# A change to a kernel

A Trainium2 kernel in raw Bass. Each change is traced through the code before it is run; then its result is given, and at the end why.

## The inputs

From the reference program:

~~~python
D_MODEL = 1024
BATCH = 1
SEQ = 512
DEPTH = 1
CHUNK = 64
EPS = 1e-6
GMLP_BLOCK = 128
GMLP_GROUPS = 4
GMLP_GROUP_DIM = 128
GMLP_WIDTH = GMLP_GROUPS * GMLP_GROUP_DIM
HG_HEADS = 8
HG_DK = 128
HG_DV = D_MODEL // HG_HEADS
HG_WIDTH = HG_HEADS * HG_DK
HG_VWIDTH = HG_HEADS * HG_DV
N_BRANCH = 2
D_FF = 4 * D_MODEL
IN_SPLITS = (GMLP_WIDTH, GMLP_WIDTH, HG_WIDTH, HG_WIDTH, HG_VWIDTH, HG_VWIDTH, D_MODEL, D_MODEL)
IN_COLS = sum(IN_SPLITS)
DEPTH_2 = 2
N_EVEN = (DEPTH_2 + 1) // 2
N_ODD = DEPTH_2 // 2
D_FF_2 = 2816
N_MOD = 9
ATT_HEADS = 4
ATT_QK_DIM = 64
ATT_V_DIM = 2 * ATT_QK_DIM
QK_COLS = ATT_HEADS * 2 * ATT_QK_DIM
ATT_WIDTH = ATT_HEADS * ATT_V_DIM
Q_BLOCK = 128
POOL_WINDOWS = (2, 4, 8, 16)
POOL_GROUPS = len(POOL_WINDOWS)
POOL_WIDTH = D_MODEL // 2
POOL_GROUP_DIM = POOL_WIDTH // POOL_GROUPS
AB_IN_WIDTH = 2 * QK_COLS + ATT_WIDTH + POOL_WIDTH
MIX_WIDTH = ATT_WIDTH + POOL_WIDTH
CONV_WIDTH = D_MODEL
CONV_K = 3
_drawn_inputs = setup_inputs
def setup_inputs(seed=0):
    out = dict(first_inputs(seed))
    for name, value in second_inputs(seed + 1).items():
        if name != "x":
            out[name + "_2"] = value
    return out
def setup_inputs(seed=0):
    import zlib
    import numpy as np
    out = dict(_drawn_inputs(seed))
    spreads = {}
    factors = {'gmlp_ln_g': 2.988,
     'gmlp_ln_b': 7.623,
     'hg_norm_g': 2.676,
     'qk_norm_g_2': 8.0,
     'lambda_q1_2': 64.0,
     'lambda_k1_2': 200.0,
     'lambda_q2_2': 4.299,
     'lambda_k2_2': 2.82,
     'subln_g_2': 2.913}
    for name, (base, spread) in spreads.items():
        noise = np.random.default_rng([zlib.crc32(name.encode()), seed]).standard_normal(out[name].shape)
        drawn = base * np.exp(spread * noise) if base else spread * noise
        out[name] = __import__('jax').numpy.asarray(drawn.astype(out[name].dtype))
    for name, factor in factors.items():
        out[name] = (out[name] * factor).astype(out[name].dtype)
    return out
~~~

## The kernel

This version passes the check below. Parts that the changes do not touch are left out, as marked.

~~~python
from contextlib import ExitStack
import concourse.bass as bass
from concourse import mybir
F32 = mybir.dt.float32
F32R = mybir.dt.float32r
I32 = mybir.dt.int32
U8 = mybir.dt.uint8
ALU = mybir.AluOpType
ACT = mybir.ActivationFunctionType
AX = mybir.AxisListType
ds = bass.ds
P = 128
EPS = 1e-6
class Steps:
    def __init__(self, sem, names, reps=1, base=0):
        self.sem, self.names, self.base, self.per = sem, list(names), base, len(names)
        assert len(set(self.names)) == self.per
        self.end = base + reps * self.per
        self.place = {n: k for k, n in enumerate(self.names)}
        self.cursor = 0
    def one(self, name):
        assert self.names[self.cursor % self.per] == name, (name, self.names[self.cursor % self.per])
        self.cursor += 1
        return 1
    def after(self, name, i=0):
        k = self.base + self.place[name] + 1
        return k + i * self.per if isinstance(i, int) else i * self.per + k
    def before(self, i=0):
        return self.base + i * self.per if isinstance(i, int) else i * self.per + self.base
# ... lines 30 to 37 left out
):
    _, S, D = x.shape
    DK = D // P
    NT = S // P
    PAN = 2 * P
    UNIT = DK * PAN
    GW = gmlp_ln_g.shape[1]
# ... lines 45 to 47 left out
    PAIRS = D // PAN
# ... lines 49 to 65 left out
    GROUPS = []
# ... lines 67 to 70 left out
    U_FFN = {}
    U_AB = U_ABO = U_C = U_CO = 0
    for l in range(2):
        for j in range(2):
# ... lines 75 to 79 left out
            for g, n in enumerate(GROUPS):
                U_FFN[l, j, g] = u
# ... lines 82 to 87 stand in the diff
        def sb(name, shape, dt, offset=None):
            size = {F32: 4, F32R: 4, I32: 4, U8: 1}[dt]
            for n in shape[1:]:
                size *= n
            if offset is None:
# ... lines 93 to 95 left out
        def sem(name):
            return ctx.enter_context(nc.semaphore(name))
        xT = sb("xT", [P, DK, S], F32)
        w_raw = sb("w_raw", [P, 2, UNIT], F32)
        w_hi = sb("w_hi", [P, 2, UNIT], F32R)
        w_lo = sb("w_lo", [P, 2, UNIT], F32R)
        a_hi = sb("a_hi", [P, DK, S], F32R)
        a_lo = sb("a_lo", [P, DK, S], F32R)
# ... lines 104 to 106 left out
        sq = sb("sq", [P, 2, S], F32)
        stats = sb("stats", [P, 2, S], F32)
        ssq, rstd = stats[:, 0, :], stats[:, 1, :]
        nt_place = cursor[0]
        nt = sb("nt", [P, 2, S], F32)
        ev = sb("ev", [P, 2, 2 * S], F32)
        hid = sb("hid", [P, 2 * S], F32)
# ... lines 114 to 129 left out
        small = sb("small", [P, 64], F32)
# ... lines 131 to 134 left out
        def ar(name, shape, dt, kb):
            return sb(name, shape, dt, arena + int(kb * KB))
# ... lines 137 to 140 left out
        b_hi = ar("b_hi", [P, DK, S], F32R, 48)
        b_lo = ar("b_lo", [P, DK, S], F32R, 64)
# ... lines 143 to 159 left out
        def level_scores(v):
            if v >= LAST:
                both = pm[:, :, 0:2 * DIAG].rearrange("p b (t n) -> p b t n", n=DIAG)
                return both[:, :, :, 0:P] if v == LV else both[:, :, :, P:DIAG]
            return pm[:, (v + 2) % 4, :].rearrange("p (t n) -> p t n", n=P // 2)
        DIAG = P + P // 2
# ... lines 166 to 177 left out
        gu = ar("gu", [P, GW // P, S], F32, 48)
# ... lines 179 to 198 left out
        out_ones_r = ar("out_ones_r", [P, P], F32R, 46)
        half_ones_r = ar("half_ones_r", [P, P], F32R, 47.5)
# ... lines 201 to 206 stand in the diff
        pm = ctx.enter_context(nc.psum_tensor("pm", [P, 4, S], F32))
        raw_landed = [sem("raw_landed0"), sem("raw_landed1")]
        hi_done = sem("weight_hi_act")
        lo_done = sem("weight_lo_dve")
        chunk_done = sem("chunk_done")
        out_taken = [sem("out_taken0"), sem("out_taken1")]
# ... lines 213 to 224 left out
        s_n_act, s_n_dve, s_n_pe = sem("norm_act"), sem("norm_dve"), sem("norm_pe")
# ... lines 226 to 233 left out
        s_mods = sem("mods")
        s_win = sem("windows_pool")
# ... lines 236 to 241 stand in the diff
                        + ["vec", "b0", "b1", "c1", "c2", "c3"])
        pre_pool = Steps(s_pre_pool, [f"add{j}{half}" for half in "ab" for j in (0, 2)])
        pre_act = Steps(s_pre_act, ["ec"])
        NORMS = ["mix", "ffn", "00", "01", "02", "10", "11", "12"]
        rows = [nt[:, 0, :], nt[:, 1, :], ev[:, 0, 0:S], ev[:, 0, S:2 * S], ev[:, 1, 0:S], ev[:, 1, S:2 * S],
                hid[:, 0:S], hid[:, S:2 * S]]
        TAIL = ["ffn", "00", "01", "02", "10", "11", "12"]
        H = [slice(0, S // 2), slice(S // 2, S)]
        tail_pe, tail_dve = Steps(s_tail_pe, TAIL), Steps(s_tail_dve, TAIL)
        norm_act, norm_dve, norm_pe = {}, {}, {}
# ... lines 252 to 291 left out
        hg_dve = Steps(s_h_dve, lv_names + ["kd0", "kd1", f"cp{LV}", f"cp{LAST}", "QQ0", "QQ1", "QQ2", "KD", "sql", "y1", "y2", "yl"],
                       reps=PAIRS, base=1)
# ... lines 294 to 302 left out
        ff_dve = Steps(s_f_dve, [f"{n}{v}" for v in range(4) for n in ("hid", "lo")], reps=FFG, base=1)
# ... lines 304 to 309 left out
        ffn_act, ffn_dve = {}, {}
        ba, bd = 0, 1
        for l in range(2):
            for j in range(2):
                for g, n in enumerate(GROUPS):
# ... lines 315 to 320 stand in the diff
        N_T = len(TILES)
        tile = [f"{h}{i}" for h, i in TILES]
        FILL = [(3, 2), (3, 2), (3, 3), (3, 2), (3, 2), (3, 3), (3, 2), (3, 2), (3, 3),
# ... lines 324 to 370 left out
        cv_act = Steps(s_c_act, ["hi"], reps=PAIRS)
# ... lines 372 to 376 left out
        def norm_cols(name):
            plain = {"mix": C_MIX, "ffn": C_FFN}
            if name in plain:
                return cols[:, plain[name]:plain[name] + DK], zero8[:, :]
            if name == "00":
                return pair_gain[:, :], mod[:, 0, 0:DK]
            l, j = int(name[0]), int(name[1])
            return mgain[:, 3 * l + j, :], mod[:, l, 3 * j * DK:(3 * j + 1) * DK]
# ... lines 385 to 389 left out
        def taken(eng, un, banks=2):
# ... lines 391 to 542 left out
        def _(pe):
            def product(slot, un, kc, hi, lo, wait_k=None, ks=None, between=None):
                pe.wait_ge(lo_done, at(un, 2, 1))
                pe.wait_ge(out_taken[slot], at(un, 1, 2 - slot))
                half_seen = False
                ks = ks or list(range(kc))
                order = [(k, b) for k in ks for b in range(2)]
                if wait_k is None:
                    order = [(k, b) for b in range(2) for k in ks]
                for k, b in order:
                    if between is not None and (k, b) == (ks[0], 1):
                        between()
                    if wait_k is not None and b == 0:
                        wait_k(k)
                    if k >= DK // 2 and not half_seen:
                        half_seen = True
                        pe.wait_ge(lo_done, at(un, 2, 2))
                    wh = w_hi[:, slot, k * PAN + b * P:k * PAN + (b + 1) * P]
                    wl = w_lo[:, slot, k * PAN + b * P:k * PAN + (b + 1) * P]
                    o = po[:, slot, b, :]
                    pe.matmul(o, wh, hi[:, k, :], start=(k == ks[0]), stop=False)
                    pe.matmul(o, wh, lo[:, k, :], start=False, stop=False)
                    mm = pe.matmul(o, wl, hi[:, k, :], start=False, stop=(k == ks[-1]))
                    if k == ks[-1]:
                        mm.then_inc(chunk_done, 1)
# ... lines 568 to 729 left out
                def ahead(j0, j1):
                    for j in range(j0, j1):
                        m = j // 16
                        sixteenth(m % 2, u0 + m, m in tokens, j % 16)
# ... lines 734 to 848 left out
            def last_down(u0, kc, wait_k):
# ... lines 850 to 863 left out
                for b, cols_ in ((0, slice(0, S)), (1, H[0]), (1, H[1])):
# ... lines 865 to 869 left out
                    for k in range(kc):
                        wh = w_hi[:, 1, k * PAN + b * P:k * PAN + (b + 1) * P]
                        wl = w_lo[:, 1, k * PAN + b * P:k * PAN + (b + 1) * P]
# ... lines 873 to 877 left out
                    else:
                        mm.then_inc(chunk_done, 1)
                    if b == 0:
                        turned(2)
# ... lines 882 to 887 stand in the diff
                for g, n in enumerate(GROUPS):
# ... lines 889 to 897 stand in the diff
                    if (l, j) == (1, 1) and g == len(GROUPS) - 1:
                        last_down(u0 + n, n, wait_k)
                        break
                    down(u0 + n, n, wait_k, then if g == len(GROUPS) - 1 else None)
# ... lines 902 to 904 left out
            def head_sum(v):
                if v == 3:
                    pe.wait_ge(s_a_act, at_act.after(f"sq{v}"))
# ... lines 908 to 1144 left out
        def _(act):
            def done(un):
                act.wait_ge(chunk_done, at(un, 2, 2))
            def weight_hi(un, halves=(0, 1), s=0):
                for h in halves:
                    part = slice(h * UNIT // 2, (h + 1) * UNIT // 2)
                    if h == 0:
                        act.wait_ge(raw_landed[s], at(un - s, 8, 16))
                        if not (isinstance(un, int) and un < 2):
                            act.wait_ge(chunk_done, at(un, 2, -2))
                    act.activation(w_hi[:, s, part], w_raw[:, s, part], ACT.Copy).then_inc(hi_done, 1)
# ... lines 1156 to 1485 left out
            def hidden_group(g, last=False):
                for k in range(DK):
                    if k < 4:
# ... lines 1489 to 1493 left out
                        act.wait_ge(s_f_dve, ff_dve.after(f"hid{k}", g))
                        act.activation(b_hi[:, 2 * k:2 * k + 2, :].rearrange("p b n -> p (b n)"), hid[:, :],
                                       ACT.Copy).then_inc(s_f_act, ff_act.one(f"hi{k}"))
                        weight_hi(un + 2, (1,), s=k % 2)
                    elif not last:
                        weight_hi(g * 8 + (U_FF + 2 + k), s=k % 2)
# ... lines 1500 to 1508 stand in the diff
                        act.activation(ev[:, 0, :], po[:, 0, :, :].rearrange("p b n -> p (b n)"), ACT.Silu)\
                            .then_inc(out_taken[0], 2)
                        weight_hi(un + 2, s=0)
                        weight_hi(un + 3, (0,), s=1)
                        act.wait_ge(out_taken[1], un + 4)
                        act.activation(b_hi[:, ds(i * 2, 2), :].rearrange("p b n -> p (b n)"), hid[:, :], ACT.Copy)\
                            .then_inc(s_w_act, ffn_act[l, j, g].one("hi"))
# ... lines 1516 to 1525 left out
            act.activation(ident_r[:, :], ident[:, :], ACT.Copy).then_inc(s_a_act, at_act.one("ir"))
            act.activation(causal_r[:, :], causal[:, :], ACT.Copy).then_inc(s_a_act, at_act.one("cr"))
# ... lines 1528 to 1693 left out
        def _(dve):
            def done(un):
                dve.wait_ge(chunk_done, at(un, 2, 2))
            def weight_lo(un, halves=(0, 1), s=0):
                for h in halves:
                    part = slice(h * UNIT // 2, (h + 1) * UNIT // 2)
                    dve.wait_ge(hi_done, at(un, 2, h + 1))
                    dve.tensor_tensor(w_lo[:, s, part], w_raw[:, s, part], w_hi[:, s, part].bitcast(F32),
                                      ALU.subtract).then_inc(lo_done, 1)
# ... lines 1703 to 1720 left out
            def add_plain(k):
                dve.wait_ge(s_n_act, norm_act["00"].after(f"sq{k}" if k < DK - 1 else "sq7b"))
                if k:
                    dve.wait_ge(s_fin_dve, fin_dve.after(f"p{k - 1}"))
                    ins = dve.tensor_tensor(plain_ssq, plain_ssq, sq[:, k % 2, :], ALU.add)
                else:
                    ins = dve.tensor_copy(plain_ssq, sq[:, 0, :])
                ins.then_inc(s_fin_dve, fin_dve.one(f"p{k}"))
            def add_sixth(name):
                na, nd = norm_act[name], norm_dve[name]
                dve.wait_ge(nd.sem, nd.after(f"add{DK - 3}"))
                for c, step in zip(H, (f"add{DK - 2}", "add6b")):
                    dve.wait_ge(s_n_act, na.after(f"sq{DK - 2}"))
                    if name == "00":
                        ins = dve.scalar_tensor_tensor(ssq[:, c], sq[:, 0, c], square_gain[:, DK - 2:DK - 1], ssq[:, c],
                                                       ALU.mult, ALU.add)
                    else:
                        ins = dve.tensor_tensor(ssq[:, c], ssq[:, c], sq[:, 0, c], ALU.add)
# ... lines 1739 to 1741 left out
            def norm_halves(name, u0, rest):
                na, nd = norm_act[name], norm_dve[name]
                gain, shift = norm_cols(name)
# ... lines 1745 to 1759 left out
                for k in range(DK):
                    if name == "00" and k == 3:
                        add_plain(DK - 1)
                    dve.wait_ge(s_n_act, na.after(f"hi{k}b"))
# ... lines 1764 to 1770 stand in the diff
                    s = (u0 + v) % 2
                    dve.wait_ge(out_taken[s], u0 + v - s + 2)
                    def gated(b, cols_=slice(0, S), s=s, v=v):
                        c = 2 * v + b
                        got = pm[:, 2, cols_] if cols_ is H[1] else po[:, s, b, cols_]
                        if gates is None:
                            return dve.tensor_tensor(xT[:, c, cols_], got, xT[:, c, cols_], ALU.add)
                        return dve.scalar_tensor_tensor(xT[:, c, cols_], got, gates[:, c:c + 1], xT[:, c, cols_],
                                                        ALU.mult, ALU.add)
                    dve.wait_ge(chunk_done, 2 * (u0 + v) + 1)
                    gated(0).then_inc(out_taken[s], 1)
                    if v == 3 and then in TAIL:
                        dve.wait_ge(s_tail_pe, tail_pe.after(then))
                        gated(1, H[0]).then_inc(s_tail_dve, tail_dve.one(then))
                        add_sixth(then)
                        def rest():
                            dve.wait_ge(chunk_done, 2 * (u0 + 3) + 2)
                            gated(1, H[1]).then_inc(out_taken[s], 1)
                        norm_halves(then, u0, rest)
# ... lines 1790 to 1796 stand in the diff
            for s in (s_h_dve, s_m_dve, s_f_dve, s_w_dve):
                dve.sem_inc(s, 1)
            for s in range(2):
                dve.sem_inc(out_taken[s], 2)
            dve.memset(small[:, :], 0.0).then_inc(s_pre_dve, pre_dve.one("zero"))
# ... lines 1802 to 2196 left out
            def last_residual(u0):
# ... lines 2198 to 2208 left out
                for v in range(3):
                    dve.wait_ge(out_taken[v % 2], u0 + v - v % 2 + 2)
                    for b in range(2):
                        dve.wait_ge(chunk_done, 2 * (u0 + v) + 1 + b)
# ... lines 2213 to 2217 left out
                dve.wait_ge(chunk_done, 2 * (u0 + 3) + 1)
# ... lines 2219 to 2221 left out
                added(3, 1, H[0]).then_inc(s_o_dve, out_dve.one("x7a"))
                dve.wait_ge(chunk_done, 2 * (u0 + 3) + 2)
                added(3, 1, H[1]).then_inc(s_o_dve, out_dve.one("x7b"))
# ... lines 2225 to 2230 stand in the diff
                    m0 = U_FFN[l, j, g] - U_FFN[l, j, 0]
                    def pair(i, ada):
                        un = i * 2 + U_FFN[l, j, g]
                        weight_lo(un + 2, s=0)
# ... lines 2235 to 2241 left out
                        dve.wait_ge(s_w_dve, fd.before(i))
# ... lines 2243 to 2245 left out
                        dve.wait_ge(s_w_act, fa.after("hi", i))
                        dve.tensor_tensor(b_lo[:, ds(i * 2, 2), :].rearrange("p b n -> p (b n)"), hid[:, :],
                                          b_hi[:, ds(i * 2, 2), :].rearrange("p b n -> p (b n)").bitcast(F32),
                                          ALU.subtract).then_inc(s_w_dve, fd.one("lo"))
                        weight_lo(un + 3, (1,), s=1)
                        if ada:
                            second_ada(m0 + 2 * i + 1)
# ... lines 2253 to 2258 stand in the diff
                    last = g == len(GROUPS) - 1
                    if (l, j, g) == (0, 0, 0):
                        dve.wait_ge(s_fin_dve, fin_dve.end)
                    if last and (l, j) == (1, 1):
                        last_residual(U_FFN[l, j, g] + n)
                        break
# ... lines 2265 to 2271 stand in the diff
            sum_ada(2 * FFG - 1)
            for k in range(15):
                ins = dve.memset(small[:, 16 + k:17 + k], 1.0 / (k + 1))
            ins.then_inc(s_a_dve, at_dve.one("inv"))
# ... lines 2276 to 2483 left out
~~~

## The check

Each version is built for the chip and then run in the instruction-level simulator with its race detector on. The run must end, and the outputs must be finite and agree with the reference within bounds. A version can fail by a data race, a semaphore race, a deadlock, NaN or inf, wrong values, a read of memory that it has not written, or a refusal by the build. The simulator fills memory that was never written with NaN and refuses most reads of bytes that still belong to an earlier tile.

## Change 1, to the kernel above

~~~diff
--- before.py
+++ after.py
@@ -82,6 +82,18 @@
                 u += n + 4
     U_END = u
     assert U_END % 2 == 0
+    SEVEN = [(0, 1), (1, 0), (1, 1)]
+    PLAIN_PAIRS = 2
+    def seven_from(l, j, g):
+        if (l, j) not in SEVEN:
+            return GROUPS[g] // 2
+        return PLAIN_PAIRS if g == 0 else 0
+    SEVEN_FIRST = {}
+    n_seven = 0
+    for l, j in SEVEN:
+        for g, n in enumerate(GROUPS):
+            SEVEN_FIRST[l, j, g] = n_seven - seven_from(l, j, g)
+            n_seven += n // 2 - seven_from(l, j, g)
     ctx = ExitStack()
     with ctx:
         cursor = [(nc.sbuf_usable_end - nc.sbuf_bytes_remaining + 31) // 32 * 32]
@@ -201,6 +213,40 @@
         def head_squares(buf, v):
             c = (0, 2, 1)[v]
             return buf[:, c:c + 2, :].rearrange("p c n -> p (c n)")
+        QT = S // 2
+        t_hi = ar("t_hi", [P, 3, 4, QT], F32R, 0)
+        t_lo = ar("t_lo", [P, 3, 4, QT], F32R, 12)
+        t_raw = ar("t_raw", [P, 3, 4, QT], F32, 12)
+        x_hi = ar("x_hi", [P, 3, UNIT // 2], F32R, 24)
+        x_lo = ar("x_lo", [P, 3, UNIT // 2], F32R, 36)
+        row_pairs = [nt[:, :, :]] + [b.rearrange("p (two n) -> p two n", two=2) for b in (ev[:, 0, :], ev[:, 1, :], hid[:, :])]
+        t1_raw = sq[:, :, :].rearrange("p a (two n) -> p (a two) n", two=2)
+        def in_ring(batch, main, extra):
+            if batch <= 4:
+                return main[:, (batch - 1) // 2, (batch - 1) % 2 * (UNIT // 2):(batch - 1) % 2 * (UNIT // 2) + UNIT // 2]
+            return extra[:, batch - 5, :]
+        def ring_hi(batch):
+            return in_ring(batch, w_hi, x_hi)
+        def ring_lo(batch):
+            return in_ring(batch, w_lo, x_lo)
+        def raw_block(s, n, k):
+            return w_raw[:, s, :].rearrange("p (k n) -> p k n", n=PAN)[:, 4 * k:4 * k + 4, n * P:(n + 1) * P]
+        def batch_raw(batch):
+            if batch <= 2:
+                return w_raw[:, batch - 1, :].rearrange("p (k n) -> p k n", n=PAN)[:, :, 0:P]
+            if batch == 3:
+                return stats[:, :, :].rearrange("p a n -> p (a n)")
+            return w_raw[:, (batch - 4) % 2, (batch - 4) // 2 * (UNIT // 2):((batch - 4) // 2 + 1) * (UNIT // 2)]
+        def batch_out(buf, batch):
+            return buf.rearrange("p (k n) -> p k n", n=P) if batch <= 2 else buf
+        def sum_block(s):
+            return stats[:, s, :].rearrange("p (k n) -> p k n", n=P)
+        def first_half(s):
+            return po[:, s, 0, 0:QT]
+        def second_half(s):
+            return po[:, s, 0, QT:S]
+        def other_bank(s):
+            return po[:, s, 1, 0:QT]
         cv = ar("cv", [P, 2, S + 2], F32, 0)
         cy = ar("cy", [P, 2, S], F32, 6)
         po = ctx.enter_context(nc.psum_tensor("po", [P, 2, 2, S], F32))
@@ -236,6 +282,9 @@
         s_w_act, s_w_dve = sem("ffn_act"), sem("ffn_dve")
         s_a_act, s_a_dve, s_a_pe = sem("at_act"), sem("at_dve"), sem("at_pe")
         s_c_act, s_c_dve = sem("cv_act"), sem("cv_dve")
+        s_x_act, s_x_dve = sem("blocks_hi_act"), sem("blocks_lo_dve")
+        s_y_act, s_y_dve, s_y_pe = sem("seven_act"), sem("seven_dve"), sem("seven_pe")
+        s_t_act, s_t_dve = sem("token_sums_act"), sem("token_sums_dve")
         s_o_pe, s_o_dve, s_o_act = sem("out_pe"), sem("out_dve"), sem("out_act")
         pre_pe = Steps(s_pre_pe, [f"x{j}{half}" for half in "ab" for j in range(QUADS)] + ["vec", "b0", "b1"])
         pre_dve = Steps(s_pre_dve, ["zero"] + [f"x{j}{half}" for half in "ab" for j in range(QUADS)]
@@ -315,6 +364,14 @@
                     ffn_act[l, j, g] = Steps(s_w_act, ["hi"], reps=n // 2, base=ba)
                     ffn_dve[l, j, g] = Steps(s_w_dve, ["lo"], reps=n // 2, base=bd)
                     ba, bd = ffn_act[l, j, g].end, ffn_dve[l, j, g].end
+        x_act = Steps(s_x_act, [f"hi{b}" for b in range(1, 6)], reps=n_seven)
+        x_dve = Steps(s_x_dve, ["lo1", "s3g", "s2g", "s4g", "s1g", "lo2", "s3u", "s2u", "s4u", "s1u", "lo3", "lo4", "lo5"],
+                      reps=n_seven)
+        y_act = Steps(s_y_act, ["u1g", "u1u", "u2g", "u2u", "u3g", "u3u", "silu21", "silu22", "silu1"], reps=n_seven)
+        y_dve = Steps(s_y_dve, ["c11g", "c11u", "c22g", "c22u", "c12g", "mul21", "mul22", "c12u", "mul1"], reps=n_seven)
+        y_pe = Steps(s_y_pe, ["p1g", "p2g", "p1u", "p2u", "p6g", "p6u", "p7g", "p7u", "p4g", "p4u"], reps=n_seven)
+        t_dve = Steps(s_t_dve, ["step", "r1", "r3", "r2", "r4", "lo2", "lo3", "lo4", "lo1"], reps=len(SEVEN))
+        t_act = Steps(s_t_act, ["hi2", "hi3", "hi4", "hi1"], reps=len(SEVEN))
         TILES = [(h, i) for h in range(3) for i in range(NT)] + [(3, i) for i in reversed(range(NT))]
         def score_bank(n):
             return 2 if n > PAIRED and n % 2 else 0
@@ -882,6 +939,77 @@
                 for h, half in enumerate("ab"):
                     pe.wait_ge(s_o_dve, out_dve.after(f"x7{half}"))
                     chunk_turned(DK - 1, (2 * h, 2 * h + 1)).then_inc(s_o_pe, out_pe.one(f"t3{half}"))
+            def block_product(o, batch, place, hi, lo, start=False):
+                wh, wl = ring_hi(batch), ring_lo(batch)
+                for k in range(4):
+                    if batch <= 3:
+                        c = slice(place * 4 * P + k * P, place * 4 * P + (k + 1) * P)
+                    else:
+                        c = slice(k * PAN + place * P, k * PAN + (place + 1) * P)
+                    pe.matmul(o, wh[:, c], hi[:, k, :], start=(start and k == 0), stop=False, skip_group_check=True)
+                    pe.matmul(o, wh[:, c], lo[:, k, :], start=False, stop=False, skip_group_check=True)
+                    mm = pe.matmul(o, wl[:, c], hi[:, k, :], start=False, stop=(k == 3), skip_group_check=True)
+                return mm
+            b11 = (a_hi[:, 0:4, H[0]], a_lo[:, 0:4, H[0]])
+            b21 = (a_hi[:, 4:8, H[0]], a_lo[:, 4:8, H[0]])
+            b22 = (a_hi[:, 4:8, H[1]], a_lo[:, 4:8, H[1]])
+            t1 = (a_hi[:, 0:4, H[1]], a_lo[:, 0:4, H[1]])
+            t2, t3, t4 = [(t_hi[:, m], t_lo[:, m]) for m in range(3)]
+            def seven_products(l, j, g, i):
+                ug = U_FFN[l, j, g] + 2 * i
+                w = SEVEN_FIRST[l, j, g] + i
+                e = SEVEN.index((l, j))
+                head = i == seven_from(l, j, g)
+                opening = head and g == 0
+                pe.wait_ge(s_x_dve, x_dve.after("lo1", w))
+                if head:
+                    pe.wait_ge(out_taken[0], ug + 2)
+                else:
+                    pe.wait_ge(s_y_act, y_act.after("silu21", w - 1))
+                block_product(first_half(0), 1, 0, *b11, start=True).then_inc(s_y_pe, y_pe.one("p1g"))
+                block_product(second_half(0), 1, 1, *b21).then_inc(s_y_pe, y_pe.one("p2g"))
+                pe.wait_ge(s_x_dve, x_dve.after("lo2", w))
+                if head:
+                    pe.wait_ge(out_taken[1], ug + 2)
+                else:
+                    pe.wait_ge(s_y_dve, y_dve.after("mul21", w - 1))
+                block_product(first_half(1), 2, 0, *b11, start=True).then_inc(s_y_pe, y_pe.one("p1u"))
+                block_product(second_half(1), 2, 1, *b21).then_inc(s_y_pe, y_pe.one("p2u"))
+                pe.wait_ge(s_x_dve, x_dve.after("lo3", w))
+                pe.wait_ge(s_y_dve, y_dve.after("c11g", w))
+                if opening:
+                    pe.wait_ge(s_t_dve, t_dve.after("lo2", e))
+                block_product(first_half(0), 3, 0, *t2).then_inc(s_y_pe, y_pe.one("p6g"))
+                pe.wait_ge(s_x_dve, x_dve.after("lo4", w))
+                if not head:
+                    pe.wait_ge(s_y_dve, y_dve.after("c12g", w - 1))
+                if opening:
+                    pe.wait_ge(s_t_dve, t_dve.after("lo1", e))
+                block_product(other_bank(0), 4, 1, *t1, start=True)
+                pe.wait_ge(s_y_dve, y_dve.after("c11u", w))
+                block_product(first_half(1), 3, 1, *t2).then_inc(s_y_pe, y_pe.one("p6u"))
+                pe.wait_ge(s_y_act, y_act.after("u2g", w))
+                if opening:
+                    pe.wait_ge(s_t_dve, t_dve.after("lo3", e))
+                block_product(first_half(0), 4, 0, *t3).then_inc(s_y_pe, y_pe.one("p7g"))
+                pe.wait_ge(s_x_dve, x_dve.after("lo5", w))
+                if not head:
+                    pe.wait_ge(s_y_dve, y_dve.after("c12u", w - 1))
+                block_product(other_bank(1), 5, 1, *t1, start=True)
+                pe.wait_ge(s_y_act, y_act.after("u2u", w))
+                block_product(first_half(1), 5, 0, *t3).then_inc(s_y_pe, y_pe.one("p7u"))
+                pe.wait_ge(lo_done, 2 * ug + 2)
+                pe.wait_ge(s_y_act, y_act.after("u3g", w))
+                if opening:
+                    pe.wait_ge(s_t_dve, t_dve.after("lo4", e))
+                block_product(first_half(0), 6, 1, *t4).then_inc(s_y_pe, y_pe.one("p4g"))
+                pe.wait_ge(s_y_dve, y_dve.after("c22g", w))
+                block_product(other_bank(0), 6, 0, *b22).then_inc(chunk_done, 2)
+                pe.wait_ge(lo_done, 2 * ug + 4)
+                pe.wait_ge(s_y_act, y_act.after("u3u", w))
+                block_product(first_half(1), 7, 1, *t4).then_inc(s_y_pe, y_pe.one("p4u"))
+                pe.wait_ge(s_y_dve, y_dve.after("c22u", w))
+                block_product(other_bank(1), 7, 0, *b22).then_inc(chunk_done, 2)
             def ffn(l, j):
                 name = f"{l}{2 * j}"
                 then = {(0, 0): "01", (0, 1): "10", (1, 0): "11"}.get((l, j))
@@ -889,9 +1017,16 @@
                     u0 = U_FFN[l, j, g]
                     if g == 0:
                         first_products(u0, name)
-                    with pe.Fori(0 if g else 1, n // 2) as i:
-                        product(0, i * 2 + u0, DK, a_hi, a_lo)
-                        product(1, i * 2 + u0 + 1, DK, a_hi, a_lo)
+                    if (l, j) in SEVEN:
+                        for i in range(1, seven_from(l, j, g)):
+                            product(0, i * 2 + u0, DK, a_hi, a_lo)
+                            product(1, i * 2 + u0 + 1, DK, a_hi, a_lo)
+                        for i in range(seven_from(l, j, g), n // 2):
+                            seven_products(l, j, g, i)
+                    else:
+                        with pe.Fori(0 if g else 1, n // 2) as i:
+                            product(0, i * 2 + u0, DK, a_hi, a_lo)
+                            product(1, i * 2 + u0 + 1, DK, a_hi, a_lo)
                     if name == "00" and g == 2:
                         modulation(FFG + 2)
                     wait_k = lambda k: pe.wait_ge(s_w_dve, ffn_dve[l, j, g].after("lo", k // 2))
@@ -1500,9 +1635,130 @@
             with act.Fori(0, FFG - 1) as g:
                 hidden_group(g)
             hidden_group(FFG - 1, last=True)
+            def block_hi(batch, l, j, g, i):
+                ug = U_FFN[l, j, g] + 2 * i
+                w = SEVEN_FIRST[l, j, g] + i
+                head = i == seven_from(l, j, g)
+                if batch <= 2:
+                    act.wait_ge(raw_landed[batch - 1], 8 * ug + 16)
+                else:
+                    act.wait_ge(s_x_dve, x_dve.after({3: "s2u", 4: "s1g", 5: "s1u", 6: "s4g", 7: "s4u"}[batch], w))
+                if head and batch <= 4:
+                    act.wait_ge(chunk_done, 2 * ug - 2 + 2 * (batch > 2))
+                elif not head and batch <= 5:
+                    act.wait_ge(s_y_pe, y_pe.after({1: "p2g", 2: "p2u", 3: "p6u", 4: "p7g", 5: "p7u"}[batch], w - 1))
+                elif not head:
+                    act.wait_ge(chunk_done, 2 * ug - 2 + 2 * (batch - 7))
+                ins = act.activation(batch_out(ring_hi(batch), batch), batch_raw(batch), ACT.Copy)
+                if batch <= 5:
+                    ins.then_inc(s_x_act, x_act.one(f"hi{batch}"))
+                else:
+                    ins.then_inc(hi_done, 2)
+            def sums_hi(l, j):
+                e = SEVEN.index((l, j))
+                shift = norm_cols(f"{l}{2 * j}")[1]
+                act.wait_ge(s_t_dve, t_dve.after("r4", e))
+                for k in range(4):
+                    ins = act.activation(t_hi[:, 0, k, :], t_raw[:, 0, k, :], ACT.Identity, bias=shift[:, 4 + k:5 + k])
+                ins.then_inc(s_t_act, t_act.one("hi2"))
+                for k in range(4):
+                    ins = act.activation(t_hi[:, 1, k, :], t_raw[:, 1, k, :], ACT.Identity, bias=small[:, 40 + k:41 + k])
+                ins.then_inc(s_t_act, t_act.one("hi3"))
+                act.activation(t_hi[:, 2], t_raw[:, 2], ACT.Copy).then_inc(s_t_act, t_act.one("hi4"))
+            def first_sum_hi(l, j):
+                act.wait_ge(chunk_done, 2 * (U_FFN[l, j, 0] + 2 * PLAIN_PAIRS))
+                act.activation(a_hi[:, 0:4, H[1]], t1_raw, ACT.Copy).then_inc(s_t_act, t_act.one("hi1"))
+            def hidden_hi(l, j, g, i):
+                act.activation(b_hi[:, 2 * i:2 * i + 2, :].rearrange("p b n -> p (b n)"), hid[:, :], ACT.Copy)\
+                    .then_inc(s_w_act, ffn_act[l, j, g].one("hi"))
+            def seven_taken(l, j, g, i):
+                un = U_FFN[l, j, g] + 2 * i
+                w = SEVEN_FIRST[l, j, g] + i
+                head = i == seven_from(l, j, g)
+                more = i + 1 < GROUPS[g] // 2
+                def ahead(batch):
+                    if more:
+                        block_hi(batch, l, j, g, i + 1)
+                def kept(step, s, q, after):
+                    act.wait_ge(s_y_pe, y_pe.after(after, w))
+                    act.activation(ev[:, 1, q * QT:(q + 1) * QT], first_half(s), ACT.Copy)\
+                        .then_inc(s_y_act, y_act.one(step))
+                if not head:
+                    act.wait_ge(s_y_dve, y_dve.after("c12g", w - 1))
+                kept("u1g", 0, 0, "p1g")
+                if not head:
+                    act.wait_ge(s_y_dve, y_dve.after("mul1", w - 1))
+                    hidden_hi(l, j, g, i - 1)
+                    act.wait_ge(s_y_dve, y_dve.after("c12u", w - 1))
+                kept("u1u", 1, 2, "p1u")
+                ahead(1)
+                kept("u2g", 0, 0, "p6g")
+                ahead(2)
+                kept("u2u", 1, 2, "p6u")
+                kept("u3g", 0, 1, "p7g")
+                if not more:
+                    next_hi(un + 2, 0)
+                ahead(3)
+                kept("u3u", 1, 3, "p7u")
+                ahead(4)
+                act.wait_ge(s_y_pe, y_pe.after("p4g", w))
+                act.activation(ev[:, 0, 2 * QT:3 * QT], first_half(0), ACT.Silu).then_inc(s_y_act, y_act.one("silu21"))
+                ahead(5)
+                ahead(6)
+                if not more:
+                    next_hi(un + 3, 1)
+                act.wait_ge(s_y_dve, y_dve.after("c22g", w))
+                act.activation(ev[:, 0, 3 * QT:4 * QT], ev[:, 0, 3 * QT:4 * QT], ACT.Silu)\
+                    .then_inc(s_y_act, y_act.one("silu22"))
+                ahead(7)
+                act.wait_ge(s_y_dve, y_dve.after("c12g", w))
+                act.activation(ev[:, 0, 0:2 * QT], ev[:, 0, 0:2 * QT], ACT.Silu).then_inc(s_y_act, y_act.one("silu1"))
+                if not more:
+                    act.wait_ge(s_y_dve, y_dve.after("mul1", w))
+                    hidden_hi(l, j, g, i)
+            def next_hi(un, s):
+                act.wait_ge(raw_landed[s], 8 * (un - s) + 16)
+                for h in range(2):
+                    part = slice(h * UNIT // 2, (h + 1) * UNIT // 2)
+                    act.activation(w_hi[:, s, part], w_raw[:, s, part], ACT.Copy).then_inc(hi_done, 1)
+            def seven_group(l, j, g, n):
+                for i in range(seven_from(l, j, g)):
+                    un = U_FFN[l, j, g] + 2 * i
+                    done(un)
+                    if i == 0:
+                        act.wait_ge(s_t_dve, t_dve.after("r4", SEVEN.index((l, j))))
+                    act.activation(ev[:, 0, :], po[:, 0, :, :].rearrange("p b n -> p (b n)"), ACT.Silu)\
+                        .then_inc(out_taken[0], 2)
+                    if i + 1 < PLAIN_PAIRS:
+                        weight_hi(un + 2, s=0)
+                        weight_hi(un + 3, (0,), s=1)
+                        act.wait_ge(out_taken[1], un + 4)
+                        hidden_hi(l, j, g, i)
+                        weight_hi(un + 3, (1,), s=1)
+                        if i == 0:
+                            sums_hi(l, j)
+                        continue
+                    block_hi(1, l, j, g, i + 1)
+                    block_hi(2, l, j, g, i + 1)
+                    act.wait_ge(out_taken[1], un + 4)
+                    hidden_hi(l, j, g, i)
+                    block_hi(3, l, j, g, i + 1)
+                    first_sum_hi(l, j)
+                    for batch in range(4, 8):
+                        block_hi(batch, l, j, g, i + 1)
+                for i in range(seven_from(l, j, g), n // 2):
+                    seven_taken(l, j, g, i)
+                if g + 1 < len(GROUPS):
+                    for v in range(2):
+                        weight_hi(U_FFN[l, j, g] + n + v + 2, s=v % 2)
+                    for batch in range(1, 8):
+                        block_hi(batch, l, j, g + 1, 0)
             def ffn(l, j, before):
                 norm_halves(f"{l}{2 * j}", before)
                 for g, n in enumerate(GROUPS):
+                    if (l, j) in SEVEN:
+                        seven_group(l, j, g, n)
+                        continue
                     with act.Fori(0, n // 2) as i:
                         un = i * 2 + U_FFN[l, j, g]
                         done(un)
@@ -1764,7 +2020,7 @@
                     dve.scalar_tensor_tensor(a_lo[:, k, :], rows[k], shift[:, k:k + 1], a_hi[:, k, :].bitcast(F32),
                                              ALU.add, ALU.subtract).then_inc(nd.sem, nd.one(f"lo{k}"))
                 weight_lo(u0 + 5, s=1)
-            def residual(u0, gates=None, then=None, more=True, beside=None):
+            def residual(u0, gates=None, then=None, more=True, beside=None, ahead=None):
                 for v in range(4):
                     if then is not None and v:
                         add_squares(then, (2 * v - 2, 2 * v - 1))
@@ -1790,7 +2046,9 @@
                         break
                     dve.wait_ge(chunk_done, 2 * (u0 + v) + 2)
                     gated(1).then_inc(out_taken[s], 1)
-                    if v < 2 or (more and (v == 2 or then is None)):
+                    if ahead is not None and v >= 2:
+                        ahead(v)
+                    elif v < 2 or (more and (v == 2 or then is None)):
                         weight_lo(u0 + v + 2, s=s)
                     if beside is not None:
                         beside(v)
@@ -2225,6 +2483,200 @@
                 dve.wait_ge(s_o_pe, out_pe.after("t3b"))
                 dve.wait_ge(stored[1], 16)
                 dve.tensor_copy(ev[:, 1, S:2 * S], pm[:, 3, :]).then_inc(s_o_dve, out_dve.one("e3b"))
+            def block_lo(batch, l, j, g, i):
+                ug = U_FFN[l, j, g] + 2 * i
+                w = SEVEN_FIRST[l, j, g] + i
+                if batch <= 5:
+                    dve.wait_ge(s_x_act, x_act.after(f"hi{batch}", w))
+                else:
+                    dve.wait_ge(hi_done, 2 * ug + 2 + 2 * (batch - 6))
+                ins = dve.tensor_tensor(batch_out(ring_lo(batch), batch), batch_raw(batch),
+                                        batch_out(ring_hi(batch), batch).bitcast(F32), ALU.subtract)
+                if batch <= 5:
+                    ins.then_inc(s_x_dve, x_dve.one(f"lo{batch}"))
+                else:
+                    ins.then_inc(lo_done, 2)
+            def block_sum(step, l, j, g, i):
+                w = SEVEN_FIRST[l, j, g] + i
+                c = step[-1]
+                s = "gu".index(c)
+                if step[:2] == "s3":
+                    dve.wait_ge(s_x_dve, x_dve.after("lo1" if c == "g" else "lo2", w))
+                    out_, a, b, op = raw_block(s, 0, 0), raw_block(s, 0, 0), raw_block(s, 1, 0), ALU.subtract
+                elif step[:2] == "s2":
+                    dve.wait_ge(s_x_dve, x_dve.after("s3" + c, w))
+                    out_, a, b, op = sum_block(s), raw_block(s, 1, 1), raw_block(s, 0, 0), ALU.subtract
+                elif step[:2] == "s4":
+                    dve.wait_ge(s_x_dve, x_dve.after("s2" + c, w))
+                    out_, a, b, op = raw_block(s, 0, 1), raw_block(s, 0, 1), sum_block(s), ALU.subtract
+                else:
+                    dve.wait_ge(s_x_dve, x_dve.after("s3" + c, w))
+                    out_, a, b, op = raw_block(s, 1, 0), raw_block(s, 1, 0), raw_block(s, 1, 1), ALU.add
+                dve.tensor_tensor(out_, a, b, op).then_inc(s_x_dve, x_dve.one(step))
+            def raw_sums(l, j):
+                e = SEVEN.index((l, j))
+                shift = norm_cols(f"{l}{2 * j}")[1]
+                dve.tensor_tensor(small[:, 40:44], shift[:, 4:8], shift[:, 0:4], ALU.subtract)\
+                    .then_inc(s_t_dve, t_dve.one("step"))
+                dve.wait_ge(s_n_dve, norm_dve[f"{l}{2 * j}"].after(f"t{DK - 1}b"))
+                def both(step, out_, a, b, op):
+                    for m in range(2):
+                        ins = dve.tensor_tensor(out_(m), a(m), b(m), op)
+                    ins.then_inc(s_t_dve, t_dve.one(step))
+                def summed(buf):
+                    return lambda m: buf[:, 2 * m:2 * m + 2, :]
+                def rows_of(first, half):
+                    return lambda m: row_pairs[first + m][:, :, H[half]]
+                both("r1", summed(t1_raw), rows_of(0, 1), rows_of(0, 0), ALU.subtract)
+                both("r3", summed(t_raw[:, 1]), rows_of(2, 1), rows_of(0, 1), ALU.subtract)
+                dve.wait_ge(s_t_dve, t_dve.after("r3", e))
+                both("r2", summed(t_raw[:, 0]), summed(t_raw[:, 1]), rows_of(0, 0), ALU.add)
+                dve.wait_ge(s_t_dve, t_dve.after("r2", e))
+                both("r4", summed(t_raw[:, 2]), rows_of(2, 0), summed(t_raw[:, 0]), ALU.subtract)
+            def sums_lo(l, j):
+                e = SEVEN.index((l, j))
+                shift = norm_cols(f"{l}{2 * j}")[1]
+                dve.wait_ge(s_t_act, t_act.after("hi2", e))
+                for k in range(4):
+                    ins = dve.scalar_tensor_tensor(t_lo[:, 0, k, :], t_raw[:, 0, k, :], shift[:, 4 + k:5 + k],
+                                                   t_hi[:, 0, k, :].bitcast(F32), ALU.add, ALU.subtract)
+                ins.then_inc(s_t_dve, t_dve.one("lo2"))
+                dve.wait_ge(s_t_act, t_act.after("hi3", e))
+                for k in range(4):
+                    ins = dve.scalar_tensor_tensor(t_lo[:, 1, k, :], t_raw[:, 1, k, :], small[:, 40 + k:41 + k],
+                                                   t_hi[:, 1, k, :].bitcast(F32), ALU.add, ALU.subtract)
+                ins.then_inc(s_t_dve, t_dve.one("lo3"))
+                dve.wait_ge(s_t_act, t_act.after("hi4", e))
+                dve.tensor_tensor(t_lo[:, 2], t_raw[:, 2], t_hi[:, 2].bitcast(F32), ALU.subtract)\
+                    .then_inc(s_t_dve, t_dve.one("lo4"))
+            def first_sum_lo(l, j):
+                dve.wait_ge(s_t_act, t_act.after("hi1", SEVEN.index((l, j))))
+                dve.tensor_tensor(a_lo[:, 0:4, H[1]], t1_raw, a_hi[:, 0:4, H[1]].bitcast(F32), ALU.subtract)\
+                    .then_inc(s_t_dve, t_dve.one("lo1"))
+            def hidden_lo(l, j, g, i):
+                dve.wait_ge(s_w_act, ffn_act[l, j, g].after("hi", i))
+                dve.tensor_tensor(b_lo[:, 2 * i:2 * i + 2, :].rearrange("p b n -> p (b n)"), hid[:, :],
+                                  b_hi[:, 2 * i:2 * i + 2, :].rearrange("p b n -> p (b n)").bitcast(F32),
+                                  ALU.subtract).then_inc(s_w_dve, ffn_dve[l, j, g].one("lo"))
+            def seven_taken(l, j, g, i):
+                un = U_FFN[l, j, g] + 2 * i
+                w = SEVEN_FIRST[l, j, g] + i
+                head = i == seven_from(l, j, g)
+                more = i + 1 < GROUPS[g] // 2
+                count = 2 * (i + 1 - seven_from(l, j, g))
+                def lo(batch):
+                    if more:
+                        block_lo(batch, l, j, g, i + 1)
+                def total(step):
+                    if more:
+                        block_sum(step, l, j, g, i + 1)
+                def first_block(c, out_):
+                    s = "gu".index(c)
+                    dve.wait_ge(s_y_act, y_act.after("u1" + c, w))
+                    dve.wait_ge(s_y_pe, y_pe.after("p2" + c, w))
+                    dve.tensor_tensor(out_, ev[:, 1, 2 * s * QT:(2 * s + 1) * QT], second_half(s), ALU.add)\
+                        .then_inc(s_y_dve, y_dve.one("c11" + c))
+                def fourth_block(c, out_):
+                    s = "gu".index(c)
+                    dve.wait_ge(s_y_act, y_act.after("u3" + c, w))
+                    dve.tensor_tensor(out_, ev[:, 1, (2 * s + 1) * QT:(2 * s + 2) * QT], other_bank(s), ALU.add)\
+                        .then_inc(s_y_dve, y_dve.one("c22" + c))
+                def second_block(c, out_):
+                    s = "gu".index(c)
+                    done(un + s)
+                    dve.tensor_tensor(out_, ev[:, 1, 2 * s * QT:(2 * s + 1) * QT], other_bank(s), ALU.add)\
+                        .then_inc(s_y_dve, y_dve.one("c12" + c))
+                first_block("g", ev[:, 0, 0:QT])
+                if not head:
+                    hidden_lo(l, j, g, i - 1)
+                first_block("u", hid[:, 0:QT])
+                lo(1)
+                total("s3g")
+                total("s2g")
+                total("s4g")
+                total("s1g")
+                lo(2)
+                total("s3u")
+                total("s2u")
+                fourth_block("g", ev[:, 0, 3 * QT:4 * QT])
+                total("s4u")
+                total("s1u")
+                if not more:
+                    weight_lo(un + 2, s=0)
+                lo(3)
+                fourth_block("u", hid[:, 3 * QT:4 * QT])
+                lo(4)
+                lo(5)
+                lo(6)
+                second_block("g", ev[:, 0, QT:2 * QT])
+                dve.wait_ge(s_y_pe, y_pe.after("p4u", w))
+                dve.wait_ge(s_y_act, y_act.after("silu21", w))
+                dve.tensor_tensor(hid[:, 2 * QT:3 * QT], ev[:, 0, 2 * QT:3 * QT], first_half(1), ALU.mult)\
+                    .then_inc(s_y_dve, y_dve.one("mul21"))
+                dve.wait_ge(s_y_act, y_act.after("silu22", w))
+                dve.wait_ge(s_y_dve, y_dve.after("c22u", w))
+                dve.tensor_tensor(hid[:, 3 * QT:4 * QT], hid[:, 3 * QT:4 * QT], ev[:, 0, 3 * QT:4 * QT], ALU.mult)\
+                    .then_inc(s_y_dve, y_dve.one("mul22"))
+                if not more:
+                    dve.wait_ge(s_y_dve, y_dve.after("c12g", w))
+                    dve.sem_inc(out_taken[0], count)
+                    weight_lo(un + 3, s=1)
+                second_block("u", hid[:, QT:2 * QT])
+                if not more:
+                    dve.wait_ge(s_y_dve, y_dve.after("c12u", w))
+                    dve.sem_inc(out_taken[1], count)
+                lo(7)
+                dve.wait_ge(s_y_act, y_act.after("silu1", w))
+                dve.wait_ge(s_y_dve, y_dve.after("c12u", w))
+                dve.tensor_tensor(hid[:, 0:2 * QT], hid[:, 0:2 * QT], ev[:, 0, 0:2 * QT], ALU.mult)\
+                    .then_inc(s_y_dve, y_dve.one("mul1"))
+                if not more:
+                    hidden_lo(l, j, g, i)
+            def blocks_ahead(v, l, j, g):
+                if v == 2:
+                    block_lo(1, l, j, g, 0)
+                    for step in ("s3g", "s2g", "s4g", "s1g"):
+                        block_sum(step, l, j, g, 0)
+                    block_lo(2, l, j, g, 0)
+                    for step in ("s3u", "s2u", "s4u", "s1u"):
+                        block_sum(step, l, j, g, 0)
+                else:
+                    for batch in range(3, 8):
+                        block_lo(batch, l, j, g, 0)
+            def seven_group(l, j, g, n):
+                if g == 0:
+                    raw_sums(l, j)
+                for i in range(seven_from(l, j, g)):
+                    un = U_FFN[l, j, g] + 2 * i
+                    last = i + 1 == PLAIN_PAIRS
+                    if last:
+                        block_lo(1, l, j, g, i + 1)
+                        for step in ("s3g", "s2g", "s4g", "s1g"):
+                            block_sum(step, l, j, g, i + 1)
+                        block_lo(2, l, j, g, i + 1)
+                        for step in ("s3u", "s2u", "s4u", "s1u"):
+                            block_sum(step, l, j, g, i + 1)
+                    else:
+                        weight_lo(un + 2, s=0)
+                    done(un + 1)
+                    dve.wait_ge(out_taken[0], un + 4)
+                    dve.wait_ge(s_w_dve, ffn_dve[l, j, g].before(i))
+                    dve.tensor_tensor(hid[:, :], ev[:, 0, :], po[:, 1, :, :].rearrange("p b n -> p (b n)"),
+                                      ALU.mult).then_inc(out_taken[1], 2)
+                    if last:
+                        hidden_lo(l, j, g, i)
+                        block_lo(3, l, j, g, i + 1)
+                        first_sum_lo(l, j)
+                        for batch in range(4, 8):
+                            block_lo(batch, l, j, g, i + 1)
+                        continue
+                    weight_lo(un + 3, (0,), s=1)
+                    hidden_lo(l, j, g, i)
+                    weight_lo(un + 3, (1,), s=1)
+                    if i == 0:
+                        sums_lo(l, j)
+                for i in range(seven_from(l, j, g), n // 2):
+                    seven_taken(l, j, g, i)
             def ffn(l, j, before):
                 for g, n in enumerate(GROUPS):
                     fd, fa = ffn_dve[l, j, g], ffn_act[l, j, g]
@@ -2253,6 +2705,8 @@
                     if (l, j) == (0, 0):
                         for i in range(n // 2):
                             pair(i, True)
+                    elif (l, j) in SEVEN:
+                        seven_group(l, j, g, n)
                     else:
                         with dve.Fori(0, n // 2) as i:
                             pair(i, False)
@@ -2265,7 +2719,9 @@
                     residual(U_FFN[l, j, g] + n, gate[:, 3 * l + 2 * j, :],
                              {(0, 0): "01", (0, 1): "10", (1, 0): "11"}[l, j] if last else None,
                              beside=(lambda v: second_ada(m0 + n + v) if m0 + n + v < FFG * DK else None)
-                             if (l, j) == (0, 0) else None)
+                             if (l, j) == (0, 0) else None,
+                             ahead=(lambda v: blocks_ahead(v, l, j, g + 1))
+                             if (l, j) in SEVEN and not last else None)
                 return U_FFN[l, j, len(GROUPS) - 1] + GROUPS[-1]
             ffn(0, 0, U_FF + 8 * FFG - 4)
             turn_ada(2 * FFG - 1)
~~~

### Trace

1. Hunks in order.
- Constants: `SEVEN`, `PLAIN_PAIRS = 2`, `SEVEN_FIRST`.
- Buffers and views: `t_hi` (arena 0-12 KiB), `t_lo`/`t_raw` (12-24), `x_hi` (24-36), `x_lo` (36-48); views of `w_hi`, `w_lo`, `w_raw`, `stats`, `sq`, `ev`, `hid`; PSUM views `first_half`, `second_half`, `other_bank` of `po`.
- Six groups of new semaphores and their `Steps`.
- PE: `block_product`, `seven_products`, new loop in `ffn`.
- ACT: `block_hi`, `sums_hi`, `seven_taken`, `next_hi`, `seven_group`.
- DVE: `residual(ahead=)`, `block_lo`, `block_sum`, `raw_sums`, `seven_taken`, `blocks_ahead`, `seven_group`.

2. Space. UNIT = 8*256 = 2048, so `x_hi` is 3*1024*4 = 12 KiB, as is `t_hi`. The arena views end at 48 KiB, where `b_hi` begins. `out_ones_r` at 46 and `half_ones_r` at 47.5 lie under `x_lo`; their later uses are left out. No overlap with `b_hi`.

3. Algebra. With A11 = `raw_block(s,0,0)`, A21 = (1,0), A12 = (0,1), A22 = (1,1): s3 = A11-A21, s2 = A22-s3, s4 = A12-s2, s1 = A21+A22. On the other side r1 = B12-B11, r3 = B22-B12, r2 = r3+B11, r4 = B21-r2. Shifts: r1 and r4 cancel, r2 takes `shift[4+k]`, and r3 takes `small[:, 40+k]`. The blocks are P1+P2, U2 = P1+P6, U3 = U2+P7, C21 = U3+P4, C22 = U3+P5, C12 = U2+P5+P3. These are the seven-product identities. Batch 4 place 1 is s1 and place 0 is s3; batch 6 place 0 is s4 and place 1 is A22; the products use them so. Values close.

4. Step order. `x_dve`: lo1, s3g, s2g, s4g, s1g, lo2, s3u, s2u, s4u, s1u, lo3, lo4, lo5, as issued both in `seven_taken` and `blocks_ahead`. `y_pe` issues p1g p2g p1u p2u p6g p6u p7g p7u p4g p4u, matching. `y_act`, `y_dve`, `t_act` and `t_dve` match too, so `one` does not assert.

5. Weight ring. Batches 1-4 fill the halves of `w_hi` slots 0 and 1; batches 5-7 use `x_hi`. Non-head overwrites wait for p2g, p2u, p6u, p7g, p7u, then chunk_done 2ug-2 and 2ug. Batch 4 is last read by p7g and batch 6 by the product that brings chunk_done to 2ug-2. At a head, 2ug-2 and 2ug cover the previous units. Closed.

6. Counts. At a head with ug, `out_taken[0]` holds the initial 2 plus ug, meeting `ug + 2`. The last pair adds `count` after c12g or c12u, and mul21's reads, which are of slot 1, precede the increment of `out_taken[1]`, since DVE waits there for c12u, which it issues after mul21; the following down product waits `un + 4`. `lo_done` rises by 2 at batches 6 and 7, giving 2ug+2 and 2ug+4. Closed.

7. Does a middle trip deadlock? DVE c22g needs u3g, which ACT issues before `ahead(3)`; that batch needs s2u, which DVE issues before c22g. ACT silu21 needs p4g, whose lo_done came from the previous trip. `ahead(6)` needs the first chunk_done, which needs c22g. `ahead(7)` needs p4u, whose lo7 is from the previous trip, and the second chunk_done, which needs c22u. No cycle.

8. Written bits. p1g has `start=True` on `po[:,0,0,0:256]`. The Trainium skill's page on PSUM says that first flag clears the bits of the whole 2 KiB bank, so p2g with start False overwrites columns 256-511 properly. p6g, p7g and p4g then accumulate on columns 0-255. `other_bank` begins with its own start. Closed for values.

9. Bank ownership. `first_half(s)` is `po[:, s, 0, 0:QT]` and `second_half(s)` is `po[:, s, 0, QT:S]`. S = 512 fp32 is 2 KiB, so both are one bank on the same partitions. PE issues `block_product(first_half(0), 1, 0, *b11, start=True).then_inc(s_y_pe, y_pe.one("p1g"))` and then at once `block_product(second_half(0), 1, 1, *b21)`, with no wait in between. ACT runs `kept("u1g", 0, 0, "p1g")`, which waits only for p1g and reads `first_half(0)`.

10. Is the read of step 9 ordered with p2g by anything else? At w = 0 the head values are p1g = 1, p2g = 2. ACT waits for s_y_pe >= 1. PE waits for nothing from ACT until p6g, through c11g. DVE's c11g does wait for both u1g and p2g, but that orders only DVE. So ACT reads bank (0,0) while twelve matmuls of p2g write it. The u side repeats this: `kept("u1u", 1, 2, "p1u")` against p2u in bank (1,0). The skill's PSUM page says that a TensorE write and a ScalarE read of one bank and quadrant collide even at disjoint columns, and that nothing arbitrates.

11. Do later reads share it? u2g waits for p6g, and p7g waits for u2g. u3g is followed by p4g, which waits for u3g. silu21 is followed by the next pair's p1g, which waits for silu21. mul21 and c12 are waited for likewise. `other_bank` is a separate bank, with c22g before its second product. Only u1g and u1u are exposed. The printed residual is different: `pm[:, 2, cols_] if cols_ is H[1]` takes the second half from another bank.

12. DVE reuse of `hid` and `ev`. `hidden_lo(i-1)` reads all of `hid`, then c11u writes `hid[:, 0:QT]` after waiting for u1u and p2u, neither implying that the read ended. The plain branch carries `dve.wait_ge(s_w_dve, ffn_dve[l, j, g].before(i))` for that; `seven_taken` has no such wait. Likewise c11g writes `ev[:, 0, 0:QT]` with mul1(w-1) unwaited on DVE: ACT's u1g needs only c12g(w-1), which precedes mul1.

13. Token sums. raw_sums reads `nt`, `ev`, `hid` after t7b; ACT's first write of `ev` waits for r4. `first_sum_hi` overwrites `a_hi[:, 0:4, H[1]]` only after chunk_done 2*(U+4), when the plain pairs are finished. The `opening` waits cover lo2, lo1, lo3 and lo4. Closed.

14. Weighing. Values, counts and progress hold. The fault met first is the unordered ACT read of a `po` bank that PE is still writing, at the first seven pair of (0,1) and at every later pair, for g and u. It depends on the checker treating a bank as one resource; the bytes themselves are disjoint. The missing same-engine waits of step 12 are a second route to the same kind of report. The forecast is a data race, by PSUM bank conflict.

Verdict before the run: it fails with a data race (chance of passing: 33 in 100).

### Result

The version failed with a data race.

~~~text
PsumBankConflict: PSUM bank conflict (core 0): Activation READ(po) and the earlier PE WRITE(po) both use PSUM bank 0, partitions 0-31, and nothing orders them: the earlier instruction is PE instruction #6994 and engine Activation is only synchronized with PE instructions through #6982.
Prior Instruction I-6987 :  PE Matmult out=[dt.float32@po_set+256:[[2048, 128], [1, 256]]] in=[dt.float32r@a_hi_53_set+3584:[[4096, 128], [1, 256]], dt.float32r@w_lo_52_set+896:[[4096, 128], [1, 128]]] start_tensor_calc=False stop_tensor_calc=True tile_size=(128, 128) tile_position=(0, 0)  update:S[seven_pe]++1
Current Instruction I-16370 : ACT Activation wait:S[seven_pe]>=1 out=[dt.float32@ev_58_set+1024:[[2048, 128], [1, 256]]] in=[dt.float32@po_set:[[2048, 128], [1, 256]], 0, 1, 0] func=ActivationFunctionType.Copy  update:S[seven_act]++1
~~~

## Trying a fix

Steps 9 and 10 found this. Activation's `S[seven_pe]>=1` is `p1g`; the Matmult at `po_set+256` is `p2g`, so `u1g` must wait for `p2g`, and likewise `u1u` for `p2u`. Step 12's missing same-engine waits, before `c11g` and `c11u`, are supplied too.

~~~diff
--- before.py
+++ after.py
@@ -1686,10 +1686,10 @@
                 if not head:
                     act.wait_ge(s_y_dve, y_dve.after("c12g", w - 1))
-                kept("u1g", 0, 0, "p1g")
+                kept("u1g", 0, 0, "p2g")
                 if not head:
                     act.wait_ge(s_y_dve, y_dve.after("mul1", w - 1))
                     hidden_hi(l, j, g, i - 1)
                     act.wait_ge(s_y_dve, y_dve.after("c12u", w - 1))
-                kept("u1u", 1, 2, "p1u")
+                kept("u1u", 1, 2, "p2u")
                 ahead(1)
                 kept("u2g", 0, 0, "p6g")
@@ -2587,7 +2587,10 @@
                     dve.tensor_tensor(out_, ev[:, 1, 2 * s * QT:(2 * s + 1) * QT], other_bank(s), ALU.add)\
                         .then_inc(s_y_dve, y_dve.one("c12" + c))
+                if not head:
+                    dve.wait_ge(s_y_dve, y_dve.after("mul1", w - 1))
                 first_block("g", ev[:, 0, 0:QT])
                 if not head:
                     hidden_lo(l, j, g, i - 1)
+                dve.wait_ge(s_w_dve, ffn_dve[l, j, g].before(i))
                 first_block("u", hid[:, 0:QT])
                 lo(1)
~~~

`p2g` and `p2u` are the last writes to their banks before `p6g` and `p6u`, which wait for `c11g` and `c11u`, so both reads become ordered. Neither product needs the read it now precedes, so no cycle arises. The DVE waits name increments that DVE has already issued. The remaining risk is a second fault hidden by the first, most likely in arena space such as `x_lo` over `out_ones_r`, or in the left-out raw loader. Chance of passing: 66 in 100.

The patched version failed with a data race.

~~~text
RaceCondition: Single-core race (core 0)
WRITE(x_hi_132) without proper synchronization with prior op READ(x_hi_132) which is PE instruction #7104, but this WRITE is only synchronized with PE instructions through #7102.
Prior Instruction I-7113 :  PE Matmult out=[dt.float32@po_set+512:[[2048, 128], [1, 256]]] in=[dt.float32r@a_lo_54_set+2304:[[4096, 128], [1, 256]], dt.float32r@x_hi_132_set+1024:[[3072, 128], [1, 128]]] start_tensor_calc=False stop_tensor_calc=False tile_size=(128, 128) tile_position=(0, 0) 
Current Instruction I-16400 : ACT Activation out=[dt.float32r@x_hi_132_set+1024:[[3072, 128], [1, 1024]]] in=[dt.float32@w_raw_50_set+1024:[[4096, 128], [1, 1024]], 0, 1, 0] func=ActivationFunctionType.Copy  update:S[weight_hi_act]+=2
~~~

### A second try, on top of the first

The run shows that the bank conflict is gone and that a second fault, which it hid, now shows. Activation I-16400 writes `x_hi` from offset 1024, which is batch 6. PE I-7113, instruction #7104, reads those bytes in `block_product(other_bank(0), 6, 0, *b22)`, but Activation is synchronized only through #7102. That product raises `chunk_done` to 2(ug-2)+2 = 2ug-2, with `ug` the next pair's first unit. `block_hi` waits for `2 * ug - 2 + 2 * (batch - 7)`, which is 2ug-4 for batch 6, the count before the product. Batch 7 waits for 2ug-2 and needs 2ug, since unit ug-1 reads it last. The change's `(batch - 7)` is one too far; `(batch - 6)` supplies both counts. The printed waits of batches 1 to 5 name their last readers.

~~~diff
--- before.py
+++ after.py
@@ -1649,5 +1649,5 @@
                     act.wait_ge(s_y_pe, y_pe.after({1: "p2g", 2: "p2u", 3: "p6u", 4: "p7g", 5: "p7u"}[batch], w - 1))
                 elif not head:
-                    act.wait_ge(chunk_done, 2 * ug - 2 + 2 * (batch - 7))
+                    act.wait_ge(chunk_done, 2 * ug - 2 + 2 * (batch - 6))
                 ins = act.activation(batch_out(ring_hi(batch), batch), batch_raw(batch), ACT.Copy)
                 if batch <= 5:
~~~

Both overwrites now follow their last readers. The first product needs `c22g`, which DVE issues before it waits for `hi6`. The second needs `u3u` and `c22u`, and `c22u` is issued before `lo6` and `lo7`, so no cycle arises. The `lo` writes follow through `hi_done`. What remains is a fault hidden behind this one, in later pairs, at a group's end, or in left-out users of the arena. Chance of passing: 77 in 100.

The patched version passed the check.

The run confirms the order for both `x_hi` batches and, with try 1, for both bank reads (not run on a chip). The patch cures both faults and keeps the seven products and their buffers. It gives up the overlap of `u1g` with p2g and of `u1u` with p2u. The two DVE waits were never run alone, so whether they were needed is not shown. No further place to mend shows in the printed lines.

## Why change 1 failed

The Trainium skill's page on PSUM gives the rule: a TensorE write and a ScalarE read of one bank and quadrant collide even at disjoint columns, and nothing arbitrates. By that page a chip would also be harmed when the two overlap (not run). The plain pairs read `po` only after `done`. For the ring, unless something else orders the last read before the overwrite, the counted wait must reach the last reader's increment; `weight_hi` waits for 2un-2, which unit un-2 completes.

The trace in hindsight. Steps 9 and 10 decided the first fault, with the right cause.

Step 5, "then chunk_done 2ug-2 and 2ug", is false: the printed formula gives 2ug-4 and 2ug-2. The trace missed this second race, and the first try's run showed it for batch 6. Batch 7 had the same slip and no run reported it; the patched version mends both.

Step 7, "`ahead(6)` needs the first chunk_done" and `ahead(7)` "the second chunk_done", is false likewise: in the failing version, with ug+2 for the next pair, they wait for 2ug, already reached, and 2ug+2, the first. Nor does `ahead(7)` need p4u there, which PE issues after that first one. Step 14, "counts and progress hold", is false for those counts.

Step 12's reuse of `ev` and `hid` stays unsettled: no message named it, and the patched version has waits for both. Step 1's "Six groups of new semaphores" is a miscount: the diff adds seven semaphores, on three lines. Step 2 left `out_ones_r` to unseen lines.

To carry over. When a change gives two halves of one PSUM bank to separate matmul groups, check that every read of one half by another engine is ordered with the writes of the other half in the same quadrant, by a wait on either side. When buffers are reused by a counted wait, put numbers into each formula and compare with the increment of the last reader.
